# Hybrid state-space mixer block with a top-two routed mixture of experts

A Trainium2 kernel in raw Bass, and a series of changes to it. Each change is traced through the code, then its result is given.

The kernel is hand-synchronised: each of the five engines runs its own program, and every cross-engine order comes from semaphore counts. Phase 1 walks 33 token tiles through projection, convolution, the state-space update and the router, and scatters token numbers into per-expert lists in DRAM. Phase 2 walks `NBLK` = 98 blocks of 128 rows: Pool gathers the rows, PE transposes them and multiplies by gate, up and down weights, ACT and DVE apply the gating and evacuate PSUM, and SP refills two weight slots, expert by expert. `dve_tables` supplies each block's list offset, weight slot and required `w_loaded` count, while `dn_full` counts finished down products on top of one early increment from `pe_end`. Phase 3 gathers two expert rows per token, adds them with their weights, normalises and stores.

## The inputs

The reference program's inputs, by name, type and shape:

~~~text
x_prompt: float32 [1, 4096, 1024]
x_sample: float32 [8, 16, 1024]
cache_conv: float32 [1, 8, 3, 1024]
state_ssm: float32 [1, 8, 8, 64, 128]
norm1_g: float32 [1, 1024]
w_in: float32 [1, 1024, 2568]
conv_w: float32 [1, 4, 1024]
conv_b: float32 [1, 1024]
dt_bias: float32 [1, 8]
a_log: float32 [1, 8]
d_skip: float32 [1, 8]
ssm_norm_g: float32 [1, 512]
ln_v_g: float32 [1, 512]
ln_v_b: float32 [1, 512]
w_spatial: float32 [1, 8, 128, 128]
b_spatial: float32 [1, 8, 128]
w_out: float32 [1, 1024, 1024]
norm2_g: float32 [1, 1024]
w_router_group: float32 [1, 1024, 4]
b_router_group: float32 [1, 4]
w_router_expert: float32 [1, 1024, 32]
b_router_expert: float32 [1, 32]
w_gate: float32 [1, 32, 1024, 256]
w_up: float32 [1, 32, 1024, 256]
w_down: float32 [1, 32, 256, 1024]
final_norm_g: float32 [1024]
~~~

## The kernel

This version passes the check below. Parts that the changes do not touch are left out, as marked.

~~~python
from contextlib import ExitStack
import concourse.bass as bass
from concourse import mybir
F32 = mybir.dt.float32
I32 = mybir.dt.int32
U32 = mybir.dt.uint32
ALU = mybir.AluOpType
ACT = mybir.ActivationFunctionType
AX = mybir.AxisListType
P = 128
D = 1024
KD = D // P
SEQ = 4096
NP = SEQ // P
NT = NP + 1
T = NT * P
SB, SL = 8, 16
H, HD = 8, 64
G, N = 2, 128
W = H * HD
CD = W + 2 * G * N
CB = CD // P
CW = 4
INP = W + CD + H + 2 * W
COL_Z, COL_X, COL_DT, COL_GU, COL_GV = 0, W, W + CD, W + CD + H, W + CD + H + W
NG, EG = 4, 8
NE = NG * EG
DE = 256
NR = NG + NE
R_G1, R_CBIAS, R_CW = 0, KD, KD + CB
R_BSP = R_CW + CW * CB
R_SG = R_BSP + H
R_BSS = R_SG + W // P
NROW = R_BSS + H
N_CONST = 5 + SB + 3 + 2 + 3 + 2
NBLK = 2 * T // P + NE
EPS = 1e-6
ARTANH = (2.000000007681758, 0.6666632164140268, 0.40024595229739224, 0.27965157758356346, 0.28157778304302755)
BIG = 1e30
class Steps:
    def __init__(self, eng, sem, fence=lambda n, k: None):
        self.eng, self.sem, self.base, self.n, self.fence = eng, sem, 0, 0, fence
    def inc(self, ins):
        self.n += 1
        ins.then_inc(self.sem, 1)
    def wait(self):
        self.eng.wait_ge(self.sem, self.base + self.n)
        self.fence(self.base, 0)
    def link(self, ins):
        self.inc(ins)
        self.wait()
    def loop_begin(self, per_turn):
        self.before, self.per_turn = self.base + self.n, per_turn
    def loop_at(self, turn):
        self.base, self.n = turn * self.per_turn + self.before, 0
    def loop_end(self, turns):
        assert self.n == self.per_turn, (self.n, self.per_turn)
        self.base, self.n = self.before + turns * self.per_turn, 0
def after(eng, sem, n):
    if isinstance(n, int) and n <= 0:
        return
    eng.wait_ge(sem, n)
DVE_TURN, POOL_TURN = 102, 32
def build(nc, x_prompt, x_sample, cache_conv, state_ssm, norm1_g, w_in, conv_w, conv_b, dt_bias, a_log,
# ... lines 65 to 68 left out
    with ctx:
        def sb(name, shape, dt=F32):
            return ctx.enter_context(nc.sbuf_tensor(name, shape, dt))
        def ps(name, shape):
            return ctx.enter_context(nc.psum_tensor(name, shape, F32))
        def sem(name):
            return ctx.enter_context(nc.semaphore(name))
        x2_d = nc.dram_tensor("x2_rows", [T, D], F32).ap()
        h2_d = nc.dram_tensor("h2_rows", [T, D], F32).ap()
        ys_d = nc.dram_tensor("expert_rows", [NBLK * P, D], F32).ap()
        slot_d = nc.dram_tensor("slot_tokens", [NE * T, 1], I32).ap()
        ARENA = KD * INP
# ... lines 81 to 157 left out
        PB = [ps(f"PB{u}", [P, 512]) for u in range(2)]
        TB = [ps(f"TB{u}", [P, 4, P]) for u in range(2)]
        SS = ps("SS", [P, 2, 512])
        YB = ps("YB", [P, 512])
        MB = ps("MB", [P, 512])
# ... lines 163 to 203 left out
        def at_tile(tiles, t):
            if isinstance(t, int):
                return tiles[t, :, :]
            return tiles[bass.ds(t, 1), :, :].rearrange("a p d -> (a p) d")
        def input_tile(t):
            if isinstance(t, int) and t == NP:
                return x_sample.rearrange("b l d -> (b l) d")
            return at_tile(x_tiles, t)
        used = [0]
        def take(n):
            used[0] += n
            assert used[0] <= ARENA, used[0]
            return arena[:, used[0] - n:used[0]]
        CMW = SB * (P + SL)
# ... lines 218 to 228 left out
        WSLOT = KD * 2 * DE + 2 * D
        SLOT = [take(WSLOT) for _ in range(2)]
        cmp_t = take(NBLK * NE).rearrange("p (b e) -> p b e", e=NE)
        tab_i = take(2 * NE).bitcast(I32)
        tab_f = take(2 * NBLK).rearrange("p (a b) -> p a b", a=2)
        tab_b = take(NBLK).bitcast(I32)
        pickk = take(2 * NT).rearrange("p (t a) -> p t a", a=2)
        pos_t = take(2 * NT * NE).rearrange("p (t e) -> p t e", e=NE)
# ... lines 237 to 241 left out
        def half(b):
            return slice(4 * b, 4 * b + 4)
        def flat(ap):
            return ap.rearrange("p a b -> p (a b)")
        class Turn:
            def __init__(self, j, u):
                self.j, self.u = j, u
                self.i = 2 * j + u
                n = self.i if isinstance(self.i, int) else None
                self.first, self.sample, self.end = n == 0, n == NP, n == NT
                self.prev = not self.first
                self.next, self.next2, self.next3 = (n is None or n + k <= NP for k in (1, 2, 3))
        def over_tiles(eng, turn, steps=None, per_turn=0):
            turn(Turn(0, 0))
            turn(Turn(0, 1))
# ... lines 257 to 268 left out
        def transpose8(pe, src, waits, done):
            for b in range(2):
                for sm, n in waits(b):
                    after(pe, s[sm], n)
                for k in range(4):
                    mm = nc.tensor.transpose(TB[b][:, k, :], src(4 * b + k), ident[:])
                mm.then_inc(s[done], 1)
        def block_of(t):
            return lambda c: t[:, c * P:(c + 1) * P]
        def project(pe, u, out, col, n, done, waits):
            for sm, v in waits:
                pe.wait_ge(s[sm], v)
            for k in range(KD):
                mm = nc.tensor.matmul(out, hT[u][:, k, :], w_in_sb[:, k, col:col + n], start=k == 0, stop=k == KD - 1)
            mm.then_inc(s[done], 1)
        def pe_turn(pe, tn):
# ... lines 285 to 289 left out
            if tn.sample:
                pe_sample_setup(pe)
            before = (lambda b: [("xT_out", 3 + b)]) if tn.first else \
                (lambda b: [("smp_st_out", SB - 1 + b)]) if tn.sample else (lambda b: [("ycT_out", 2 * i - 1 + b)])
            transpose8(pe, block_of(xbc), lambda b: [(f"xbc{b}_out", i + 1)] + before(b), "xbcT_full")
            cum, tot = (tri_s, blk_s) if tn.sample else (tri, ones)
            pe.wait_ge(s["dt_ready"], i + 1)
# ... lines 297 to 311 left out
            pe.wait_ge(s["xc_ready"], i + 1)
            after(pe, s["dec_ready"], i)
            pe.wait_ge(*((s["ein_ready"], 1) if tn.first else (s["lg_read"], i)))
            for g in range(G):
# ... lines 316 to 337 left out
            pe.wait_ge(s["xw_ready"], i + 1)
            after(pe, s["gated_ready"], i)
            for h in range(H):
                c = slice(h * HD, (h + 1) * HD)
# ... lines 342 to 378 left out
        def pe_router(pe, i, banks, banked=True):
            pe.wait_ge(s["h2_ready"], i)
            transpose8(pe, block_of(h2), banks, "h2T_full")
            pe.wait_ge(s["h2T_out"], 2 * i)
            pe.wait_ge(*((s["ein_ready"], i + 1) if banked else (s["smp_dec_out"], 1)))
            for k in range(KD):
                mm = nc.tensor.matmul(lg_p, tT[:, k, :], wr_sb[:, k, :], start=k == 0, stop=k == KD - 1)
            mm.then_inc(s["logits_done"], 1)
        def pe_rank(pe, i):
            pe.wait_ge(s["pick_ready"], i)
            pe.wait_ge(s["cb_read"], min(i + 1, NT) if isinstance(i, int) else i + 1)
            nc.tensor.matmul(rk_p, stri[:], oh[:, 2, :], start=True, stop=True)
            nc.tensor.matmul(cnt_p, ones[:], oh[:, 2, :], start=True, stop=True).then_inc(s["rank_done"], 1)
        def pe_sample_setup(pe):
            pe.wait_ge(smp_cache_loaded, 16)
            pe.wait_ge(s["state_ready"], NP + 1)
            R = SB * (CW - 1)
# ... lines 396 to 407 left out
        def pe_sample_states(pe):
# ... lines 409 to 417 left out
            for b in range(4):
                mm = nc.tensor.matmul(sd_p[:, b * SB:(b + 1) * SB], adt_e[:, b * P:(b + 1) * P], row_s[:], start=True, stop=True)
            mm.then_inc(s["smp_dec_full"], 1)
            for n in range(8):
                after(pe, s["smp_new"], n)
                nc.tensor.matmul(SS[:, 1, :], xw[:, (n // 2) * P:(n // 2 + 1) * P],
                                 flat(bmask[:, n // 4, half(n % 2), :]), start=True, stop=True).then_inc(s["states_done"], 1)
        def pe_end(pe, tn):
            pe_router(pe, NT, lambda b: [("ycT_out", 2 * NT - 1 + b)], False)
            pe_rank(pe, NT)
            for k in range(4):
                mm = nc.tensor.transpose(YB[:, k * P:(k + 1) * P], state[:, k * P:(k + 1) * P], ident[:])
                if k == 0:
                    mm.then_inc(s["dn_full"], 1)
            mm.then_inc(s["stateT_full"], 1)
        def pe_phase1(pe):
            pe.wait_ge(s["consts"], 1)
            pe.wait_ge(s["x_scaled"], 1)
            transpose8(pe, block_of(x_in[0]), lambda b: [], "xT_full")
            pe.wait_ge(const_loaded, 16 * N_CONST)
            nc.tensor.transpose(MB[:, 0:NROW], rows[0:NROW, :], ident[0:NROW, 0:NROW]).then_inc(s["cols_full"], 1)
            pe.wait_ge(ws_loaded, 16)
            for b in range(2):
                for k in range(4):
                    mm = nc.tensor.transpose(SS[:, b, k * P:(k + 1) * P], xc[:, 4 * b + k, :], ident[:])
            mm.then_inc(s["ws_full"], 1)
            pe.wait_ge(s["x_scaled"], 2)
            transpose8(pe, block_of(x_in[1]), lambda b: [("xT_out", 1 + b)], "xT_full")
            pe.wait_ge(s["w_scaled"], 1)
            project(pe, 0, PB[0][:, :], COL_X, 512, "proj0", [("xT_out", 2)])
            project(pe, 0, PB[1][:, :], COL_X + 512, 512, "proj1", [])
            project(pe, 0, PB[0][:, :], COL_GU, 512, "proj_gu", [("xbc0_out", 1)])
            project(pe, 0, PB[1][:, :], COL_GV, 512, "proj_gv", [("xbc1_out", 1)])
            project(pe, 0, dt_p, COL_DT, H, "dt_done", [("cols_out", 1)])
            project(pe, 0, PB[1][:, :], COL_Z, 512, "proj_z", [("gv_out", 1)])
            pe.wait_ge(s["ws_out"], 2)
            over_tiles(pe, lambda tn: pe_turn(pe, tn))
        def act_turn(act, tn):
# ... lines 456 to 488 left out
            act.wait_ge(s["xb_full"], 2 * i + 1)
            after(act, s["gated_ready"], i)
            nc.scalar.activation(xtok[:, :], flat(TB[0][:, :, :]), ACT.Copy).then_inc(s["xb_out"], 1)
            act.wait_ge(s["xb_full"], 2 * i + 2)
            after(act, s["states_done"], i)
            nc.scalar.activation(btok[:, :], flat(TB[1][:, 0:2, :]), ACT.Copy).then_inc(s["xb_out"], 1)
            if tn.next:
# ... lines 496 to 523 left out
            for b in range(2):
                act.wait_ge(s["ycT_full"], 2 * i + 1 + b)
                after(act, s["logits_done"], i)
                nc.scalar.activation(tT[:, half(b), :], TB[b][:, :, :], ACT.Copy).then_inc(s["ycT_out"], 1)
            act.wait_ge(s["x2_half"], 2 * (i + 1))
            after(act, h2_stored, 16 * i)
            after(act, s["h2T_full"], 2 * i)
            nc.scalar.activation(h2[:, :], x_res[u][:, :], ACT.Square, accum_out=sq[:, 1:2]).then_inc(s["x2sq_ready"], 1)
        def act_xsq(act, j, u):
            act.wait_ge(x_loaded[u], 16 * (j + 1))
            nc.scalar.activation(flat(hT[u][:, :, :]), x_in[u][:, :], ACT.Square, accum_out=sq[:, 0:1]).then_inc(s["xsq_ready"], 1)
        def act_xT(act, t, u):
            for b in range(2):
                act.wait_ge(s["xT_full"], 2 * t + 1 + b)
                nc.scalar.activation(hT[u][:, half(b), :], TB[b][:, :, :], ACT.Copy).then_inc(s["xT_out"], 1)
        def act_h2T(act, i):
            for b in range(2):
                act.wait_ge(s["h2T_full"], 2 * i - 1 + b)
                nc.scalar.activation(tT[:, half(b), :], TB[b][:, :, :], ACT.Copy).then_inc(s["h2T_out"], 1)
        def act_sample_setup(act):
            R = SB * (CW - 1)
            act.wait_ge(s["smp_cache_T"], 1)
            for b in range(2):
                for k in range(4):
                    ins = nc.scalar.activation(xT_s[:, 4 * b + k, :, 0:CW - 1],
                                               SS[:, b, k * R:(k + 1) * R].rearrange("p (q l) -> p q l", q=SB), ACT.Copy)
                ins.then_inc(s["smp_cache_out"], 1)
            for q in range(SB):
                act.wait_ge(s["smp_st_T"], q + 1)
                nc.scalar.activation(st_T[:, q, :], flat(TB[q % 2][:, :, :]), ACT.Copy).then_inc(s["smp_st_out"], 1)
        def act_end(act):
            act_h2T(act, NT)
            act.wait_ge(s["gexin_ready"], NT)
            nc.scalar.activation(gexo[:, :], gex[:, :], ACT.Exp).then_inc(s["gexout_ready"], 1)
            act.wait_ge(s["stateT_full"], 1)
            nc.scalar.activation(tmp[:, :], YB[:, :], ACT.Copy).then_inc(s["stateT_out"], 1)
# ... lines 560 to 580 left out
        V = nc.vector
        def per_head(ap):
            return ap.rearrange("p (h a) -> p h a", a=1).broadcast_to([P, H, HD])
        def heads(ap):
            return ap.rearrange("p (h d) -> p h d", h=H)
# ... lines 586 to 678 left out
        def over(mask, n):
            return mask[:, :].rearrange("p (a t) -> p a t", a=1).broadcast_to([P, n, P])
        def dve_scale_x(dve, t, u):
            dve.wait_ge(s["xr_ready"], t + 1)
            V.tensor_scalar(x_in[u][:, :], x_in[u][:, :], rs[:, 0:1], None, ALU.mult).then_inc(s["x_scaled"], 1)
        def dve_v(dve, st, t):
            dve.wait_ge(s["gv_out"], t + 1)
            st.inc(V.bn_stats(bn6[:, :], gv[:, :]))
            st.wait()
            if not isinstance(t, int):
                V.memset(spare[:, 3:4], 0.0)
            V.bn_aggr(mv[:, :], bn6[:, :]).then_inc(s["bn_ready"], 1)
            dve.wait_ge(s["vr_ready"], t + 1)
            st.link(V.tensor_scalar(gv[:, :], gv[:, :], mv[:, 0:1], rs[:, 4:5], ALU.subtract, ALU.mult))
            st.link(V.tensor_tensor(gv[:, :], gv[:, :], lng_b[:, :], ALU.mult))
            V.tensor_tensor(gv[:, :], gv[:, :], lnb_b[:, :], ALU.add).then_inc(s["v_ready"], 1)
        def dve_dt(dve, st, t):
            dve.wait_ge(s["dt_done"], t + 1)
            V.tensor_tensor(dtw[:, 0, :], dt_p, dtb_b, ALU.add).then_inc(s["dt_read"], 1)
            dve.wait_ge(s["dt_read"], t + 1)
            V.scalar_tensor_tensor(out=dtw[:, 1, :], in0=dtw[:, 0, :], scalar=-1.0, in1=dtw[:, 0, :],
                                   op0=ALU.mult, op1=ALU.min).then_inc(s["dtneg_ready"], 1)
            dve.wait_ge(s["dtexp_ready"], t + 1)
            st.link(V.tensor_scalar(dtw[:, 3, :], dtw[:, 2, :], 2.0, None, ALU.add))
            V.reciprocal(dtw[:, 4, :], dtw[:, 3, :]).then_inc(s["dtrec_ready"], 1)
        def first_max(st, src, n, iota, best, key, work, onehot):
            st.link(V.tensor_reduce(best, src, AX.X, ALU.max))
            st.link(V.tensor_scalar(work, src, best, None, ALU.is_equal))
            st.link(V.tensor_tensor(work, work, iota, ALU.mult))
            st.link(V.tensor_reduce(key, work, AX.X, ALU.min))
            st.link(V.tensor_scalar(onehot, iota, key, None, ALU.is_equal))
# ... lines 710 to 725 left out
        def dve_slots(dve, st, i):
# ... lines 727 to 750 left out
            st.wait()
            V.tensor_scalar(tok_id[:, :], tok_id[:, :], float(P), None, ALU.add).then_inc(s["slots_ready"], 1)
            dve.wait_ge(s["slots_ready"], i)
        def dve_sample_masks(dve, st):
# ... lines 755 to 766 left out
        def dve_sample_states(dve, st):
            dve.wait_ge(s["smp_dec_out"], 1)
            for n in range(8):
                b, w = n // 2, n % 2
                o = st_old[:, half(w), b, :]
                d = st_dec[:, b * SB + 4 * w:b * SB + 4 * w + 4].rearrange("p (q a) -> p q a", a=1).broadcast_to([P, 4, N])
                dve.wait_ge(s["states_done"], NP + 1 + n)
                st.link(V.tensor_tensor(o, o, d, ALU.mult))
                V.tensor_tensor(o, o, SS[:, 1, :].rearrange("p (q n) -> p q n", q=4), ALU.add).then_inc(s["smp_new"], 1)
        def dve_phase1(dve):
# ... lines 777 to 782 left out
            dve.wait_ge(s["eout_a"], 1)
            st.link(V.tensor_scalar(aneg_b[:, :], aneg_b[:, :], -1.0, None, ALU.mult))
            dve.wait_ge(s["cols_full"], 1)
            V.tensor_copy(cols[:, :], MB[:, 0:NROW]).then_inc(s["cols_out"], 1)
# ... lines 787 to 791 left out
            for k in range(KD):
                if k % 4 == 0:
                    dve.wait_ge(win_loaded[k // 4], 16)
                ins = V.tensor_scalar(w_in_sb[:, k, :], w_in_sb[:, k, :], cols[:, R_G1 + k:R_G1 + k + 1], None, ALU.mult)
            ins.then_inc(s["w_scaled"], 1)
            dve.wait_ge(wout_loaded, 16)
            for k in range(W // P):
                ins = V.tensor_scalar(w_out_sb[:, k, :], w_out_sb[:, k, :], cols[:, R_SG + k:R_SG + k + 1], None, ALU.mult)
            ins.then_inc(s["w_scaled"], 1)
            dve_v(dve, st, 0)
            dve_dt(dve, st, 0)
            over_tiles(dve, lambda tn: dve_turn(dve, st, tn), st, DVE_TURN)
            return st
        def fence(n, k):
            if not isinstance(n, int):
                nc.gpsimd.tensor_tensor(spare[:, k:k + 1], neg_half[:, 0:1], neg_half[:, 0:1], ALU.mult)
        def root(pool, st, out, in_, scale, n):
            st.link(nc.gpsimd.tensor_scalar(out, in_, scale, EPS, ALU.mult, ALU.add))
            return nc.gpsimd.tensor_tensor(out, out, neg_half[:, 0:n], ALU.pow)
        def pool_turn(pool, st, tn):
            i, j, u = tn.i, tn.j, tn.u
            if tn.end:
                pool_scatter(pool, NT)
                return
            after(pool, s["ydiag_done"], i)
            pool.wait_ge(s["dt_ready"], i + 1)
            nc.gpsimd.tensor_tensor(dec[:, :, :], over(tri_s if tn.sample else tri, H),
                                    adt[:, :].rearrange("p (h a) -> p h a", a=1).broadcast_to([P, H, P]),
                                    ALU.mult).then_inc(s["trid_ready"], 1)
            if tn.sample:
                pool.wait_ge(s["dt_done"], NT)
                nc.gpsimd.memset(cmask[:, :, :], 0.0).then_inc(s["smp_zero"], 1)
            if tn.prev:
                pool_scatter(pool, i)
            if tn.next2:
                pool.wait_ge(s["xsq_ready"], i + 3)
                fence(i, 1)
                root(pool, st, rs[:, 0:1], sq[:, 0:1], 1.0 / D, 1).then_inc(s["xr_ready"], 1)
            pool.wait_ge(s["ysq_ready"], i + 1)
            fence(i, 1)
            root(pool, st, rs[:, 2:4], sq[:, 2:4], 1.0 / 256, 2).then_inc(s["yr_ready"], 1)
            if tn.next:
                pool_v_dt(pool, st, i + 1)
            if isinstance(i, int) and i == NP - 1:
                pool.wait_ge(s["dt_done"], NT)
                nc.gpsimd.memset(ws_nat[:, :, :], 0.0).then_inc(s["smp_zero"], 1)
            pool.wait_ge(s["x2sq_ready"], i + 1)
            fence(i, 1)
            root(pool, st, rs[:, 1:2], sq[:, 1:2], 1.0 / D, 1).then_inc(s["x2r_ready"], 1)
        def pool_v_dt(pool, st, t):
            pool.wait_ge(s["bn_ready"], t + 1)
            fence(t, 1)
            root(pool, st, rs[:, 4:5], mv[:, 1:2], 1.0, 1).then_inc(s["vr_ready"], 1)
            g = nc.gpsimd
            pool.wait_ge(s["dtrec_ready"], t + 1)
            after(pool, s["xw_ready"], t)
            r, r2, a = dtw[:, 5, :], dtw[:, 6, :], dtw[:, 7, :]
            st.link(g.tensor_tensor(r, dtw[:, 2, :], dtw[:, 4, :], ALU.mult))
            st.link(g.tensor_tensor(r2, r, r, ALU.mult))
            st.link(g.tensor_scalar(a, r2, ARTANH[4], ARTANH[3], ALU.mult, ALU.add))
            for k in (2, 1, 0):
                st.link(g.tensor_tensor(a, a, r2, ALU.mult))
                st.link(g.tensor_scalar(a, a, ARTANH[k], None, ALU.add))
            st.inc(g.tensor_scalar(dtw[:, 3, :], dtw[:, 0, :], 0.0, None, ALU.max))
            st.link(g.tensor_tensor(a, a, r, ALU.mult))
            st.link(g.tensor_tensor(dt_t[:, :], a, dtw[:, 3, :], ALU.add))
            g.tensor_tensor(adt[:, :], dt_t[:, :], aneg_b[:, :], ALU.mult).then_inc(s["dt_ready"], 1)
        def pool_scatter(pool, i):
            pool.wait_ge(s["slots_ready"], i)
            fence(i, 2)
            if isinstance(i, int) and i == 1:
                pool.wait_ge(slots_zeroed, 16 * 8)
            for k in range(2):
                nc.gpsimd.indirect_dma_start(out=slot_d[:, :], out_offset=bass.IndirectOffsetOnAxis(ap=slots[:, k:k + 1], axis=0),
                                             in_=slots[:, 2:3], in_offset=None).then_inc(scattered, 16)
        def pool_phase1(pool):
            g = nc.gpsimd
            st = Steps(pool, pool_step, fence)
            def select(out, in_, op, fill, base, pattern, mult):
                st.link(g.affine_select(out=out, in_=in_, compare_op=op, fill=fill, base=base, pattern=pattern,
                                        channel_multiplier=mult))
            g.memset(neg_half[:], -0.5).then_inc(s["started"], 1)
            st.inc(g.memset(ident[:], 0.0))
            st.inc(g.memset(ones[:], 1.0))
# ... lines 876 to 888 left out
            st.inc(g.iota(iota_i[:, NR:NR + 1], pattern=[[1, 1]], base=0, channel_multiplier=1))
            st.link(g.iota(iota_i[:, NR + 1:], pattern=[[1, NBLK]], base=0, channel_multiplier=0))
            st.inc(g.tensor_copy(iota_g[:], iota_i[:, 0:NG]))
            st.inc(g.tensor_copy(iota_e[:], iota_i[:, NG:NR]))
# ... lines 893 to 902 left out
        def sp_turn(sp, tn):
# ... lines 904 to 912 left out
            if tn.next:
                after(sp, x2_stored, 16 * i)
                sp.dma_start(x_res[v][:, :], input_tile(i + 1)).then_inc(res_loaded[v], 16)
            if isinstance(i, int) and i == NP - 1:
# ... lines 917 to 940 left out
            def row(dst, src):
                sp.dma_start(dst, src).then_inc(const_loaded, 16)
                count[0] += 1
# ... lines 944 to 973 left out
        TAB_OFF, TAB_SLOT, TAB_WAIT = 0, 1, 2
# ... lines 975 to 977 left out
        def over_blocks(eng, turn):
            turn(0, 0, False)
            turn(0, 1, False)
            last = NBLK // 2 - 1
            with eng.Fori(1, last) as j:
                turn(j, 0, False)
                turn(j, 1, False)
            turn(last, 0, False)
            turn(last, 1, True)
        def dve_tables(dve, st):
            cnt, nb, pend, pstart = eqt[:, :], em[:, :], oh[:, 0, :], oh[:, 1, :]
            st.link(V.tensor_scalar(tab_i[:, 0:NE], carry[:, :], float(P - 1), None, ALU.add))
            st.link(V.tensor_scalar(tab_i[:, NE:2 * NE], tab_i[:, 0:NE], 7, None, ALU.logical_shift_right))
            st.link(V.tensor_copy(nb, tab_i[:, NE:2 * NE]))
            st.link(V.tensor_tensor_scan(out=pend, data0=ones[:, 0:NE], data1=nb, initial=0.0, op0=ALU.mult, op1=ALU.add))
            st.inc(V.tensor_tensor(pstart, pend, nb, ALU.subtract))
            st.link(V.tensor_scalar(pend_i[:, :], pend, 1.0, None, ALU.add))
            shape = [P, NBLK, NE]
            def over_b(x):
                return x.rearrange("p (a e) -> p a e", a=1).broadcast_to(shape)
            def over_e(x):
                return x.rearrange("p (b a) -> p b a", a=1).broadcast_to(shape)
            st.link(V.tensor_tensor(cmp_t, over_b(pend), over_e(iota_b[:, :]), ALU.is_le))
            st.link(V.tensor_reduce(tab_f[:, 0, :], cmp_t, AX.X, ALU.add))
            st.link(V.tensor_scalar(tab_f[:, 0, :], tab_f[:, 0, :], float(NE - 1), float(-NE), ALU.min, ALU.add))
            st.link(V.tensor_tensor(cmp_t, over_b(iota_e[:, :]), over_e(tab_f[:, 0, :]), ALU.is_equal))
            st.link(V.tensor_tensor(cmp_t, cmp_t, over_b(pstart), ALU.mult))
            st.link(V.tensor_reduce(tab_f[:, 1, :], cmp_t, AX.X, ALU.add))
            st.link(V.tensor_tensor(tab_f[:, 1, :], iota_b[:, :], tab_f[:, 1, :], ALU.subtract))
            st.link(V.tensor_scalar(tab_f[:, 1, :], tab_f[:, 1, :], float(T // P - 1), float(P), ALU.min, ALU.mult))
            st.link(V.scalar_tensor_tensor(out=tab_f[:, 1, :], in0=tab_f[:, 0, :], scalar=float(T), in1=tab_f[:, 1, :],
                                           op0=ALU.mult, op1=ALU.add))
            st.inc(V.tensor_scalar(tab[:, TAB_OFF, :], tab_f[:, 1, :], float(NE * T), None, ALU.add))
            st.inc(V.tensor_scalar(tab[:, TAB_WAIT, :], tab_f[:, 0, :], float(NE + 1), 48.0, ALU.add, ALU.mult))
            st.link(V.tensor_scalar(tab_b[:, :], tab_f[:, 0, :], float(NE), None, ALU.add))
            st.link(V.tensor_scalar(tab_b[:, :], tab_b[:, :], 1, None, ALU.bitwise_and))
            V.tensor_scalar(tab[:, TAB_SLOT, :], tab_b[:, :], float(WSLOT), None, ALU.mult).then_inc(s["tables"], 1)
            shape2 = [P, 2 * NT, NE]
            def over_t(x):
                return x.rearrange("p (a e) -> p a e", a=1).broadcast_to(shape2)
# ... lines 1018 to 1022 left out
            st.link(V.scalar_tensor_tensor(out=rowpos[:, :, :], in0=pickk[:, :, :], scalar=float(P), in1=picks[:, :, 2:4],
                                           op0=ALU.mult, op1=ALU.add))
        def sp_phase2(sp):
            def load(e, slot):
                w = SLOT[slot]
                gup = w[:, 0:KD * 2 * DE].rearrange("p (k n) -> p k n", k=KD)
                dn = w[:, KD * 2 * DE:].rearrange("p (k n) -> p k n", k=2)
                def of(x):
                    return x[0, e, :, :] if isinstance(e, int) else x[0, bass.ds(e, 1), :, :].rearrange("a k n -> (a k) n")
                sp.dma_start(gup[:, :, 0:DE], of(w_gate).rearrange("(k p) n -> p k n", p=P)).then_inc(w_loaded, 16)
                sp.dma_start(gup[:, :, DE:], of(w_up).rearrange("(k p) n -> p k n", p=P)).then_inc(w_loaded, 16)
                sp.dma_start(dn, of(w_down).rearrange("(k p) n -> p k n", p=P)).then_inc(w_loaded, 16)
            sp.wait_ge(ssm_stored, 32)
            sp.wait_ge(s["smp_new"], 8)
            load(0, 0)
            sp.wait_ge(w_loaded, 48)
            load(1, 1)
            sp.wait_ge(s["tables"], 1)
            with sp.Fori(1, NE // 2) as m:
                for c in range(2):
                    e = 2 * m + c
                    before = sp.value_load(pend_i[0:1, bass.ds(e - 2, 1)], min_val=1, max_val=NBLK + 1)
                    sp.wait_ge(w_loaded, 48 * e)
                    sp.wait_ge(s["dn_full"], before)
                    load(e, c)
        def pool_phase2(pool):
            pool.wait_ge(scattered, 32 * NT)
            pool.wait_ge(h2_stored, 16 * NT)
            pool.wait_ge(s["tables"], 1)
            def numbers(b, u, j):
                off = pool.value_load(tab[0:1, TAB_OFF, bass.ds(b, 1)], min_val=0, max_val=(NE - 1) * T + T - P)
                pool.dma_start(idx[u][:, :], slot_d[bass.ds(off, P), :]).then_inc(idx_loaded[u], 16)
            def turn(j, u, last):
                b = 2 * j + u
                if not last:
                    numbers(b + 1, 1 - u, j)
                pool.wait_ge(idx_loaded[u], 16 * (j + 1))
                after(pool, s["gx_T"], 2 * (b - 1))
                after(pool, s["fenced"], b)
                nc.gpsimd.tensor_tensor(spare[:, 1:2], neg_half[:, 0:1], neg_half[:, 0:1], ALU.mult).then_inc(s["fenced"], 1)
                nc.gpsimd.indirect_dma_start(out=x_in[u][:, :], out_offset=None, in_=h2_d[:, :],
                                             in_offset=bass.IndirectOffsetOnAxis(ap=idx[u][:, 0:1], axis=0)).then_inc(gathered[u], 16)
                pool.wait_ge(gathered[u], 16 * (j + 1))
            numbers(0, 0, 0)
            over_blocks(pool, turn)
        def pe_rows(pe, u, j):
            b = 2 * j + u
            pe.wait_ge(gathered[u], 16 * (j + 1))
            for k in range(2):
                after(pe, s[f"gx_out{k}"], b)
                for c in range(4):
                    x = x_in[u][:, (4 * k + c) * P:(4 * k + c + 1) * P]
                    mm = nc.tensor.transpose(TB[k][:, c, :], x, ident[:])
                mm.then_inc(s["gx_T"], 1)
        def pe_gate_up(pe, u, j):
            b = 2 * j + u
            slot = pe.value_load(tab[0:1, TAB_SLOT, bass.ds(b, 1)], min_val=0, max_val=WSLOT)
            ready = pe.value_load(tab[0:1, TAB_WAIT, bass.ds(b, 1)], min_val=48, max_val=48 * NE)
            pe.wait_ge(w_loaded, ready)
            for k in range(2):
                pe.wait_ge(s[f"gx_out{k}"], b + 1)
            after(pe, s["hb_ready"], b - 1)
            for k in range(KD):
                mm = nc.tensor.matmul(PB[u][:, :], hT[u][:, k, :], arena[:, bass.ds(slot + k * 2 * DE, 2 * DE)],
                                      start=k == 0, stop=k == KD - 1)
            mm.then_inc(s["gu_full"], 1)
        def pe_phase2(pe):
# ... lines 1090 to 1093 left out
            pe.wait_ge(s["smp_new"], 8)
            def turn(j, u, last):
                b = 2 * j + u
                nj, nu = (j, 1) if u == 0 else (j + 1, 0)
                if not last:
                    pe_rows(pe, nu, nj)
                    pe_gate_up(pe, nu, nj)
                pe.wait_ge(s["hb_ready"], b + 1)
                after(pe, s["hbT_out"], b)
                for k in range(2):
                    mm = nc.tensor.transpose(YBv[:, k, :], hb2[u][:, k * P:(k + 1) * P], ident[:])
                mm.then_inc(s["hbT_full"], 1)
                slot = pe.value_load(tab[0:1, TAB_SLOT, bass.ds(b, 1)], min_val=0, max_val=WSLOT)
                pe.wait_ge(s["hbT_out"], b + 1)
                for n in range(2):
                    after(pe, s[f"dn_out{n}"], b)
                    for k in range(2):
                        mm = nc.tensor.matmul(SS[:, n, :], hTb[:, k, :],
                                              arena[:, bass.ds(slot + KD * 2 * DE + k * D + n * 512, 512)],
                                              start=k == 0, stop=k == 1)
                mm.then_inc(s["dn_full"], 1)
            pe_rows(pe, 0, 0)
            pe_gate_up(pe, 0, 0)
            over_blocks(pe, turn)
        def act_phase2(act):
            act.wait_ge(x2_stored, 16 * NT)
            def rows0(b, u):
                act.wait_ge(s["gx_T"], 2 * b + 1)
                after(act, s["gu_full"], b - 1)
                nc.scalar.activation(hT[u][:, half(0), :], TB[0][:, :, :], ACT.Copy).then_inc(s["gx_out0"], 1)
            def turn(j, u, last):
                b = 2 * j + u
                if not last:
                    rows0(b + 1, 1 - u)
                act.wait_ge(s["gu_full"], b + 1)
                after(act, s["hb_ready"], b - 1)
                nc.scalar.activation(silu_g[u], PB[u][:, 0:DE], ACT.Silu).then_inc(s["silu_out"], 1)
                act.wait_ge(s["hbT_full"], b + 1)
                after(act, s["dn_full"], b + 1)
                nc.scalar.activation(hTb, YBv, ACT.Copy).then_inc(s["hbT_out"], 1)
                act.wait_ge(s["dn_full"], b + 2)
                after(act, ys_stored[u], 16 * j)
                nc.scalar.activation(x_res[u][:, 0:512], SS[:, 0, :], ACT.Copy).then_inc(s["dn_out0"], 1)
                act.wait_ge(s["dn_out1"], b + 1)
                act.wait_ge(s["dn_out0"], b + 1)
                act.dma_start(at_tile(ys_tiles, b), x_res[u][:, :]).then_inc(ys_stored[u], 16)
            rows0(0, 0)
            over_blocks(act, turn)
        def dve_phase2(dve):
            def rows1(b, u):
                dve.wait_ge(s["gx_T"], 2 * b + 2)
                after(dve, s["gu_full"], b - 1)
                V.tensor_copy(hT[u][:, half(1), :], TB[1][:, :, :]).then_inc(s["gx_out1"], 1)
            def turn(j, u, last):
                b = 2 * j + u
                if not last:
                    rows1(b + 1, 1 - u)
                dve.wait_ge(s["silu_out"], b + 1)
                after(dve, s["hbT_full"], b - 1)
                V.tensor_tensor(hb2[u], silu_g[u], PB[u][:, DE:], ALU.mult).then_inc(s["hb_ready"], 1)
                dve.wait_ge(s["dn_full"], b + 2)
                after(dve, ys_stored[u], 16 * j)
                V.tensor_copy(x_res[u][:, 512:], SS[:, 1, :]).then_inc(s["dn_out1"], 1)
            dve.wait_ge(x2_stored, 16 * NT)
            rows1(0, 0)
            over_blocks(dve, turn)
        def over_out(eng, turn):
            turn(0, 0)
            turn(0, 1)
            with eng.Fori(1, NP // 2) as j:
                turn(j, 0)
                turn(j, 1)
            turn(NP // 2, 0)
        def sp_phase3(sp):
            sp.wait_ge(s["dn_full"], NBLK + 1)
            sp.dma_start(gf_b, final_norm_g.rearrange("(a n) -> a n", a=1).broadcast_to([P, D])).then_inc(gf_loaded, 16)
            for u in range(2):
                sp.wait_ge(s["gx_T"], 2 * NBLK)
                sp.dma_start(x_in[u][:, :], x2_tiles[u, :, :]).then_inc(fx_loaded[u], 16)
            def turn(j, u):
                t = 2 * j + u
                sp.wait_ge(s["fin_out"], t + 1)
                known = isinstance(t, int)
                out = y_sample.rearrange("b l d -> (b l) d") if known and t == NP else at_tile(y_tiles, t)
                sp.dma_start(out, fin_o[u]).then_inc(fy_stored[u], 16)
                if not known or t + 2 <= NP:
                    sp.dma_start(x_in[u][:, :], at_tile(x2_tiles, t + 2)).then_inc(fx_loaded[u], 16)
            turn(0, 0)
            turn(0, 1)
            with sp.Fori(1, NP // 2 - 1) as j:
                turn(j, 0)
                turn(j, 1)
            for t in range(NP - 2, NT):
                turn(t // 2, t % 2)
            for u in range(2):
                sp.wait_ge(fy_stored[u], 16 * (NP // 2 + 1 - u))
            for sm, n in ((convp_stored, 1), (convs_stored, CW - 1), (vs_stored, 1), (ssm_stored, 2), (x2_stored, NT), (h2_stored, NT)):
                sp.wait_ge(sm, 16 * n)
        def pool_phase3(pool, st):
            for u in range(2):
                pool.wait_ge(ys_stored[u], 16 * (NBLK // 2))
            def turn(j, u):
                t = 2 * j + u
                pool.wait_ge(s["fin_idx"], t + 1)
                after(pool, s["fin_out"], t - 1)
                fence(t, 2)
                for k in range(2):
                    nc.gpsimd.indirect_dma_start(out=y_row[u][k], out_offset=None, in_=ys_d[:, :],
                                                 in_offset=bass.IndirectOffsetOnAxis(ap=fidx[u][:, k:k + 1], axis=0)).then_inc(fy_gathered[u], 16)
                if isinstance(t, int) and t == 0:
                    return
                pool_r(t - 1)
            def pool_r(t):
                pool.wait_ge(s["fin_sq"], t + 1)
                fence(t, 1)
                nc.gpsimd.tensor_scalar(rs[:, 0:1], sq[:, 0:1], 1.0 / D, EPS, ALU.mult, ALU.add).then_inc(pool_fin, 1)
                pool.wait_ge(pool_fin, t + 1)
                nc.gpsimd.tensor_tensor(rs[:, 0:1], rs[:, 0:1], neg_half[:, 0:1], ALU.pow).then_inc(s["fin_r"], 1)
            over_out(pool, turn)
            pool_r(NP)
        def act_phase3(act):
            def turn(j, u):
                t = 2 * j + u
                act.wait_ge(fin_add, t + 1)
                nc.scalar.activation(fin_s, x_in[u][:, :], ACT.Square, accum_out=sq[:, 0:1]).then_inc(s["fin_sq"], 1)
                act.wait_ge(s["fin_sq"], t + 1)
            over_out(act, turn)
        def dve_phase3(dve):
            def turn(j, u):
                t = 2 * j + u
                known = isinstance(t, int)
                dve.wait_ge(fx_loaded[u], 16 * (j + 1))
                dve.wait_ge(fy_gathered[u], 32 * (j + 1))
                if not known or t + 2 <= NP:
                    src = rowpos[:, t + 2, :] if known else rowpos[:, bass.ds(t + 2, 1), :].rearrange("p a c -> p (a c)")
                    V.tensor_copy(fidx[u][:, :], src).then_inc(s["fin_idx"], 1)
                w = picks[:, t, 4:6] if known else picks[:, bass.ds(t, 1), 4:6].rearrange("p a c -> p (a c)")
                after(dve, s["fin_out"], t)
                V.tensor_copy(wts[:, :], w).then_inc(fin_w, 1)
                dve.wait_ge(fin_w, t + 1)
                V.scalar_tensor_tensor(out=x_in[u][:, :], in0=y_row[u][0], scalar=wts[:, 0:1], in1=x_in[u][:, :],
                                       op0=ALU.mult, op1=ALU.add).then_inc(fin_one, 1)
                dve.wait_ge(fin_one, t + 1)
                V.scalar_tensor_tensor(out=x_in[u][:, :], in0=y_row[u][1], scalar=wts[:, 1:2], in1=x_in[u][:, :],
                                       op0=ALU.mult, op1=ALU.add).then_inc(fin_add, 1)
                dve.wait_ge(s["fin_r"], t + 1)
                after(dve, fy_stored[u], 16 * j)
                V.scalar_tensor_tensor(out=fin_o[u], in0=x_in[u][:, :], scalar=rs[:, 0:1], in1=gf_b,
                                       op0=ALU.mult, op1=ALU.mult).then_inc(s["fin_out"], 1)
# ... lines 1243 to 1254 left out
        def _(pe):
            pe_phase1(pe)
            pe_phase2(pe)
        @block.scalar
        def _(act):
            act_phase1(act)
            act_phase2(act)
            act_phase3(act)
        @block.vector
        def _(dve):
            st = dve_phase1(dve)
            dve_tables(dve, st)
            dve_phase2(dve)
            dve_phase3(dve)
        @block.gpsimd
        def _(pool):
            st = pool_phase1(pool)
            pool_phase2(pool)
            pool_phase3(pool, st)
        @block.sync
        def _(sp):
            sp_phase1(sp)
            sp_phase2(sp)
            sp_phase3(sp)
_INS = ["x_prompt", "x_sample", "cache_conv", "state_ssm", "norm1_g", "w_in", "conv_w", "conv_b", "dt_bias", "a_log",
# ... lines 1280 to 1282 left out
_OUTS = [(1, SEQ, D), (SB, SL, D), (1, 1, CW - 1, CD), (1, 1, H, HD, N), (1, SB, CW - 1, CD), (1, SB, H, HD, N),
         (1, SB, SL, W)]
def kernel(**inputs):
# ... lines 1286 to 1290 left out
    for name in _INS:
        a = _np.ascontiguousarray(inputs[name])
        arrays[f"in_{name}"] = a
        args.append(nc.dram_tensor(f"in_{name}", a.shape, mybir.dt.from_np(a.dtype), kind="ExternalInput").ap())
    for i, shape in enumerate(_OUTS):
        args.append(nc.dram_tensor(f"out_{i}", shape, F32, kind="ExternalOutput").ap())
# ... lines 1297 to 1300 left out
~~~

## The check

Each version is built for the chip and then run in the instruction-level simulator with its race detector on. The run must end, and the outputs must be finite and agree with the reference within bounds. A version can fail by a data race (a PSUM bank conflict among them), a semaphore race, a deadlock, NaN or inf, wrong values, a read of memory that it has not written, or a refusal by the build. The simulator fills memory that was never written with NaN and refuses most reads of bytes that still belong to an earlier tile.

## Change 1, to the kernel above

~~~diff
--- before.py
+++ after.py
@@ -427,8 +427,6 @@
             pe_rank(pe, NT)
             for k in range(4):
                 mm = nc.tensor.transpose(YB[:, k * P:(k + 1) * P], state[:, k * P:(k + 1) * P], ident[:])
-                if k == 0:
-                    mm.then_inc(s["dn_full"], 1)
             mm.then_inc(s["stateT_full"], 1)
         def pe_phase1(pe):
             pe.wait_ge(s["consts"], 1)
@@ -991,7 +989,7 @@
             st.link(V.tensor_copy(nb, tab_i[:, NE:2 * NE]))
             st.link(V.tensor_tensor_scan(out=pend, data0=ones[:, 0:NE], data1=nb, initial=0.0, op0=ALU.mult, op1=ALU.add))
             st.inc(V.tensor_tensor(pstart, pend, nb, ALU.subtract))
-            st.link(V.tensor_scalar(pend_i[:, :], pend, 1.0, None, ALU.add))
+            st.link(V.tensor_copy(pend_i[:, :], pend))
             shape = [P, NBLK, NE]
             def over_b(x):
                 return x.rearrange("p (a e) -> p a e", a=1).broadcast_to(shape)
~~~

The change removes the `dn_full` increment that `pe_end` attaches to its first state transpose, and fills `pend_i` with `pend` instead of `pend` plus one. Two things are to be checked: whether every value written to `pend_i` and read in `sp_phase2` lies within the bounds of its `value_load`, and whether each remaining wait on `dn_full` can be met by increments issued independently of it.

`dve_tables` forms `nb` as each expert's token count plus 127, shifted right by 7, and `pend` as its running sum. The 2 * T = 8448 assignments fill at most 97 blocks, so every entry stays under the declared maximum of `NBLK + 1` = 99. The declared minimum of 1 now holds only if expert 0 owns a block, which depends on the routing. The circle below needs no empty expert, so this place does not decide.

`dn_full` now enters phase 2 at 0, and its remaining increments sit on the last down matmul of each block in `pe_phase2`. For block 0, ACT still meets `after(act, s["dn_full"], b + 1)`, a wait for 1, ahead of the copy into `hTb` that increments `hbT_out`.

PE transposes `hb2[0]`, raises `hbT_full` to 1 and stops at `pe.wait_ge(s["hbT_out"], b + 1)`, which also needs 1. The down matmul that would raise `dn_full` comes after that wait. ACT therefore waits for a product whose input it has not yet copied, and PE waits for that copy. DVE, SP and Pool stop behind them.

Verdict: it deadlocks.

Result: the version deadlocked.

~~~text
DeadlockException: Deadlock detected!
simulate(): machine quiescent with 8 timeline(s) still parked — deadlock:
  Core 0: PE waits for ACT, ACT waits for PE.
  The program has branches, so an instruction said to be still to come may never run.
  Core 0: PE is stuck at I-6885 (FusedRegOps, just before kernel.py:1109): hbT_out (Sem203) is 0 and must be >= 1. ACT I-3284 (Activation, kernel.py:1131) would add 1, but ACT is stuck at it; 5 more instructions would add to it.
  Core 0: ACT is stuck at I-3284 (Activation, kernel.py:1131): dn_full (Sem204) is 0 and must be >= 1. PE I-2035 (Matmult, kernel.py:1109) would add 1, but comes 7 instructions after I-6885, where PE is stuck; 5 more instructions would add to it.
[cut]
~~~

## Change 2, to the kernel above

~~~diff
--- before.py
+++ after.py
@@ -427,8 +427,6 @@
             pe_rank(pe, NT)
             for k in range(4):
                 mm = nc.tensor.transpose(YB[:, k * P:(k + 1) * P], state[:, k * P:(k + 1) * P], ident[:])
-                if k == 0:
-                    mm.then_inc(s["dn_full"], 1)
             mm.then_inc(s["stateT_full"], 1)
         def pe_phase1(pe):
             pe.wait_ge(s["consts"], 1)
@@ -991,7 +989,7 @@
             st.link(V.tensor_copy(nb, tab_i[:, NE:2 * NE]))
             st.link(V.tensor_tensor_scan(out=pend, data0=ones[:, 0:NE], data1=nb, initial=0.0, op0=ALU.mult, op1=ALU.add))
             st.inc(V.tensor_tensor(pstart, pend, nb, ALU.subtract))
-            st.link(V.tensor_scalar(pend_i[:, :], pend, 1.0, None, ALU.add))
+            st.link(V.tensor_copy(pend_i[:, :], pend))
             shape = [P, NBLK, NE]
             def over_b(x):
                 return x.rearrange("p (a e) -> p a e", a=1).broadcast_to(shape)
@@ -1032,17 +1030,16 @@
                 sp.dma_start(gup[:, :, 0:DE], of(w_gate).rearrange("(k p) n -> p k n", p=P)).then_inc(w_loaded, 16)
                 sp.dma_start(gup[:, :, DE:], of(w_up).rearrange("(k p) n -> p k n", p=P)).then_inc(w_loaded, 16)
                 sp.dma_start(dn, of(w_down).rearrange("(k p) n -> p k n", p=P)).then_inc(w_loaded, 16)
+                sp.wait_ge(w_loaded, 48 * (e + 1))
             sp.wait_ge(ssm_stored, 32)
             sp.wait_ge(s["smp_new"], 8)
             load(0, 0)
-            sp.wait_ge(w_loaded, 48)
             load(1, 1)
             sp.wait_ge(s["tables"], 1)
             with sp.Fori(1, NE // 2) as m:
                 for c in range(2):
                     e = 2 * m + c
-                    before = sp.value_load(pend_i[0:1, bass.ds(e - 2, 1)], min_val=1, max_val=NBLK + 1)
-                    sp.wait_ge(w_loaded, 48 * e)
+                    before = sp.value_load(pend_i[0:1, bass.ds(e - 2, 1)], min_val=0, max_val=NBLK)
                     sp.wait_ge(s["dn_full"], before)
                     load(e, c)
         def pool_phase2(pool):
@@ -1058,8 +1055,6 @@
                     numbers(b + 1, 1 - u, j)
                 pool.wait_ge(idx_loaded[u], 16 * (j + 1))
                 after(pool, s["gx_T"], 2 * (b - 1))
-                after(pool, s["fenced"], b)
-                nc.gpsimd.tensor_tensor(spare[:, 1:2], neg_half[:, 0:1], neg_half[:, 0:1], ALU.mult).then_inc(s["fenced"], 1)
                 nc.gpsimd.indirect_dma_start(out=x_in[u][:, :], out_offset=None, in_=h2_d[:, :],
                                              in_offset=bass.IndirectOffsetOnAxis(ap=idx[u][:, 0:1], axis=0)).then_inc(gathered[u], 16)
                 pool.wait_ge(gathered[u], 16 * (j + 1))
@@ -1103,8 +1098,8 @@
                 for k in range(2):
                     mm = nc.tensor.transpose(YBv[:, k, :], hb2[u][:, k * P:(k + 1) * P], ident[:])
                 mm.then_inc(s["hbT_full"], 1)
+                pe.wait_ge(s["hbT_out"], b + 1)
                 slot = pe.value_load(tab[0:1, TAB_SLOT, bass.ds(b, 1)], min_val=0, max_val=WSLOT)
-                pe.wait_ge(s["hbT_out"], b + 1)
                 for n in range(2):
                     after(pe, s[f"dn_out{n}"], b)
                     for k in range(2):
@@ -1129,9 +1124,9 @@
                 after(act, s["hb_ready"], b - 1)
                 nc.scalar.activation(silu_g[u], PB[u][:, 0:DE], ACT.Silu).then_inc(s["silu_out"], 1)
                 act.wait_ge(s["hbT_full"], b + 1)
-                after(act, s["dn_full"], b + 1)
+                after(act, s["dn_full"], b)
                 nc.scalar.activation(hTb, YBv, ACT.Copy).then_inc(s["hbT_out"], 1)
-                act.wait_ge(s["dn_full"], b + 2)
+                act.wait_ge(s["dn_full"], b + 1)
                 after(act, ys_stored[u], 16 * j)
                 nc.scalar.activation(x_res[u][:, 0:512], SS[:, 0, :], ACT.Copy).then_inc(s["dn_out0"], 1)
                 act.wait_ge(s["dn_out1"], b + 1)
@@ -1151,7 +1146,7 @@
                 dve.wait_ge(s["silu_out"], b + 1)
                 after(dve, s["hbT_full"], b - 1)
                 V.tensor_tensor(hb2[u], silu_g[u], PB[u][:, DE:], ALU.mult).then_inc(s["hb_ready"], 1)
-                dve.wait_ge(s["dn_full"], b + 2)
+                dve.wait_ge(s["dn_full"], b + 1)
                 after(dve, ys_stored[u], 16 * j)
                 V.tensor_copy(x_res[u][:, 512:], SS[:, 1, :]).then_inc(s["dn_out1"], 1)
             dve.wait_ge(x2_stored, 16 * NT)
@@ -1165,7 +1160,7 @@
                 turn(j, 1)
             turn(NP // 2, 0)
         def sp_phase3(sp):
-            sp.wait_ge(s["dn_full"], NBLK + 1)
+            sp.wait_ge(s["dn_full"], NBLK)
             sp.dma_start(gf_b, final_norm_g.rearrange("(a n) -> a n", a=1).broadcast_to([P, D])).then_inc(gf_loaded, 16)
             for u in range(2):
                 sp.wait_ge(s["gx_T"], 2 * NBLK)
@@ -1196,7 +1191,6 @@
                 t = 2 * j + u
                 pool.wait_ge(s["fin_idx"], t + 1)
                 after(pool, s["fin_out"], t - 1)
-                fence(t, 2)
                 for k in range(2):
                     nc.gpsimd.indirect_dma_start(out=y_row[u][k], out_offset=None, in_=ys_d[:, :],
                                                  in_offset=bass.IndirectOffsetOnAxis(ap=fidx[u][:, k:k + 1], axis=0)).then_inc(fy_gathered[u], 16)
@@ -1205,7 +1199,6 @@
                 pool_r(t - 1)
             def pool_r(t):
                 pool.wait_ge(s["fin_sq"], t + 1)
-                fence(t, 1)
                 nc.gpsimd.tensor_scalar(rs[:, 0:1], sq[:, 0:1], 1.0 / D, EPS, ALU.mult, ALU.add).then_inc(pool_fin, 1)
                 pool.wait_ge(pool_fin, t + 1)
                 nc.gpsimd.tensor_tensor(rs[:, 0:1], rs[:, 0:1], neg_half[:, 0:1], ALU.pow).then_inc(s["fin_r"], 1)
~~~

The change starts `dn_full` from zero and lowers its waits and `pend_i` by one, moves the `w_loaded` wait into `load`, drops Pool fences from `pool_phase2` and `pool_phase3`, and swaps two PE lines. Two things are to be checked: whether Pool's reads of `idx`, `fidx` and `sq` stay ordered after their writers, and whether `sp_phase2`'s wait on `dn_full` is valid for every `before`, including zero.

`numbers` fills `idx[u]` with 16 increments of `idx_loaded[u]`, one load in flight per buffer, and Pool waits for 16 * (j + 1) before its gather. The copy into `fidx` increments `fin_idx` and the activation writing `sq` increments `fin_sq`; Pool waits for t + 1 of each. The Trainium skill, "DMA: Bandwidth & Descriptors", puts a DMA's waits on the issuing sequencer before dispatch. The removed multiplications wrote only `spare`, so these waits carry the whole order.

Each of the 98 blocks adds one to `dn_full` on its last down matmul. `before` is `pend[e - 2]`, the blocks of experts 0 to e - 2, so that count ends all reads of expert e - 2's slot. At 0 no block reads those weights, the wait passes at once, and the closing `w_loaded` wait in `load` has seen the slot's earlier load land. One limit of the kernel above stays: if expert e - 1 is empty between used experts, PE's look-ahead into expert e waits for a load that waits for PE's current block.

ACT's `after(act, s["dn_full"], b)` skips block 0 and otherwise covers every reader of the old `hTb`; b + 1 covers block b's `SS`. The swapped load reads `tab`, which `pe_gate_up` already read.

Verdict: it passes the check.

Result: the version passed the check.

## Change 3, on top of change 2

~~~diff
--- before.py
+++ after.py
@@ -1030,16 +1030,17 @@
                 sp.dma_start(gup[:, :, 0:DE], of(w_gate).rearrange("(k p) n -> p k n", p=P)).then_inc(w_loaded, 16)
                 sp.dma_start(gup[:, :, DE:], of(w_up).rearrange("(k p) n -> p k n", p=P)).then_inc(w_loaded, 16)
                 sp.dma_start(dn, of(w_down).rearrange("(k p) n -> p k n", p=P)).then_inc(w_loaded, 16)
-                sp.wait_ge(w_loaded, 48 * (e + 1))
             sp.wait_ge(ssm_stored, 32)
             sp.wait_ge(s["smp_new"], 8)
             load(0, 0)
+            sp.wait_ge(w_loaded, 48)
             load(1, 1)
             sp.wait_ge(s["tables"], 1)
             with sp.Fori(1, NE // 2) as m:
                 for c in range(2):
                     e = 2 * m + c
                     before = sp.value_load(pend_i[0:1, bass.ds(e - 2, 1)], min_val=0, max_val=NBLK)
+                    sp.wait_ge(w_loaded, 48 * e)
                     sp.wait_ge(s["dn_full"], before)
                     load(e, c)
         def pool_phase2(pool):
@@ -1055,6 +1056,8 @@
                     numbers(b + 1, 1 - u, j)
                 pool.wait_ge(idx_loaded[u], 16 * (j + 1))
                 after(pool, s["gx_T"], 2 * (b - 1))
+                after(pool, s["fenced"], b)
+                nc.gpsimd.tensor_tensor(spare[:, 1:2], neg_half[:, 0:1], neg_half[:, 0:1], ALU.mult).then_inc(s["fenced"], 1)
                 nc.gpsimd.indirect_dma_start(out=x_in[u][:, :], out_offset=None, in_=h2_d[:, :],
                                              in_offset=bass.IndirectOffsetOnAxis(ap=idx[u][:, 0:1], axis=0)).then_inc(gathered[u], 16)
                 pool.wait_ge(gathered[u], 16 * (j + 1))
@@ -1098,8 +1101,8 @@
                 for k in range(2):
                     mm = nc.tensor.transpose(YBv[:, k, :], hb2[u][:, k * P:(k + 1) * P], ident[:])
                 mm.then_inc(s["hbT_full"], 1)
+                slot = pe.value_load(tab[0:1, TAB_SLOT, bass.ds(b, 1)], min_val=0, max_val=WSLOT)
                 pe.wait_ge(s["hbT_out"], b + 1)
-                slot = pe.value_load(tab[0:1, TAB_SLOT, bass.ds(b, 1)], min_val=0, max_val=WSLOT)
                 for n in range(2):
                     after(pe, s[f"dn_out{n}"], b)
                     for k in range(2):
@@ -1191,6 +1194,7 @@
                 t = 2 * j + u
                 pool.wait_ge(s["fin_idx"], t + 1)
                 after(pool, s["fin_out"], t - 1)
+                fence(t, 2)
                 for k in range(2):
                     nc.gpsimd.indirect_dma_start(out=y_row[u][k], out_offset=None, in_=ys_d[:, :],
                                                  in_offset=bass.IndirectOffsetOnAxis(ap=fidx[u][:, k:k + 1], axis=0)).then_inc(fy_gathered[u], 16)
@@ -1199,6 +1203,7 @@
                 pool_r(t - 1)
             def pool_r(t):
                 pool.wait_ge(s["fin_sq"], t + 1)
+                fence(t, 1)
                 nc.gpsimd.tensor_scalar(rs[:, 0:1], sq[:, 0:1], 1.0 / D, EPS, ALU.mult, ALU.add).then_inc(pool_fin, 1)
                 pool.wait_ge(pool_fin, t + 1)
                 nc.gpsimd.tensor_tensor(rs[:, 0:1], rs[:, 0:1], neg_half[:, 0:1], ALU.pow).then_inc(s["fin_r"], 1)
~~~

The change restores the Pool fences, the `w_loaded` waits outside `load` and the `TAB_SLOT` load ahead of the `hbT_out` wait, keeping the `dn_full` count that starts at zero. Two things are to be checked: whether `sp_phase2`'s wait on `dn_full` is valid for every `before`, including zero, and whether a `w_loaded` count reached in `pe_gate_up` means that expert's three transfers have landed.

`dn_full` counts from 0, one increment on the last down matmul of each of 98 blocks. `before` is `pend[e - 2]`, the number of blocks owned by experts 0 to e - 2, and `load(e, c)` refills the slot expert e - 2 used. The Trainium skill, "TensorE: Matmul & The Clock Gate", states that matmuls complete in program order, so this count also ends the gate and up reads. At 0 no block reads those weights: the wait passes at once, and `sp.wait_ge(w_loaded, 48 * e)` has already seen the slot's previous load land. PE's look-ahead into a block of expert e - 1 needs 48 * e, also present. As in the kernel above, a look-ahead that skips an empty expert e - 1 would wait for a load that waits for PE's current block.

`load` starts three transfers of 16 increments. The wait for 48 precedes `load(1, 1)`, and 48 * e precedes each later `load(e, c)`, so one expert's transfers are in flight at a time. `TAB_WAIT` holds 48 * (expert + 1), reachable only with all three landed.

At turn b, `after(pool, s["fenced"], b)` finds b earlier increments. The early `TAB_SLOT` load reads `tab`, which `pe_gate_up` read before the first turn.

Verdict: it passes the check.

Result: the version passed the check.
